# A change to a kernel

A Trainium2 kernel in raw Bass. Each change is traced through the code before it is run; then its result is given, and at the end why.

## The inputs

From the reference program:

~~~python
D_MODEL = 1024
BATCH = 1
SEQ = 512
DEPTH = 2
CHUNK = 64
N_MIXERS = 2
EPS = 1e-6
SSD_EXPAND = 2
SSD_D_INNER = SSD_EXPAND * D_MODEL
SSD_HEAD_DIM = 64
SSD_N_HEADS = SSD_D_INNER // SSD_HEAD_DIM
SSD_N_GROUPS = 8
SSD_HEADS_PER_GROUP = SSD_N_HEADS // SSD_N_GROUPS
SSD_D_STATE = 128
SSD_CONV_W = 4
SSD_BC_DIM = SSD_N_GROUPS * SSD_D_STATE
SSD_CONV_DIM = SSD_D_INNER + 2 * SSD_BC_DIM
SSD_IN_DIM = SSD_D_INNER + SSD_CONV_DIM + SSD_N_HEADS
SC_WIDTH = D_MODEL
SC_CONV_W = 3
FFN_HIDDEN = 2816
FFN_CONV_W = 3
N_SSD_LAYERS = (DEPTH + 1) // 2
N_SC_LAYERS = DEPTH // 2
kernel_name = "hybrid_ssd_shortconv_convffn_sandwich"
_drawn_inputs = setup_inputs
def setup_inputs(seed: int = 0) -> dict:
    key = jax.random.key(seed)
    ks = jax.random.split(key, 20)
    f32 = jnp.float32
    nrm = lambda k, shape, s: jax.random.normal(k, shape, f32) * s
    x = jax.random.normal(ks[0], (BATCH, SEQ, D_MODEL), f32)
    gains = lambda k: 1.0 + nrm(k, (DEPTH, D_MODEL), 0.02)
    dt0 = jnp.exp(jax.random.uniform(ks[8], (N_SSD_LAYERS, SSD_N_HEADS), f32,
                                     np.float32(np.log(1e-3)), np.float32(np.log(1e-1))))
    return {
        "x": x,
        "mix_pre_g": gains(ks[1]),
        "mix_post_g": gains(ks[2]),
        "ffn_pre_g": gains(ks[3]),
        "ffn_post_g": gains(ks[4]),
        "ssd_w_in": nrm(ks[5], (N_SSD_LAYERS, D_MODEL, SSD_IN_DIM), D_MODEL ** -0.5),
        "ssd_conv_w": nrm(ks[6], (N_SSD_LAYERS, SSD_CONV_W, SSD_CONV_DIM), SSD_CONV_W ** -0.5),
        "ssd_conv_b": nrm(ks[7], (N_SSD_LAYERS, SSD_CONV_DIM), 0.01),
        "ssd_dt_bias": dt0 + jnp.log(-jnp.expm1(-dt0)),
        "ssd_A_log": jnp.log(jax.random.uniform(ks[9], (N_SSD_LAYERS, SSD_N_HEADS), f32, 1.0, 16.0)),
        "ssd_D": 1.0 + nrm(ks[10], (N_SSD_LAYERS, SSD_N_HEADS), 0.1),
        "ssd_norm_w": 1.0 + nrm(ks[11], (N_SSD_LAYERS, SSD_D_INNER), 0.02),
        "ssd_w_out": nrm(ks[12], (N_SSD_LAYERS, SSD_D_INNER, D_MODEL), SSD_D_INNER ** -0.5),
        "sc_w_in": nrm(ks[13], (N_SC_LAYERS, D_MODEL, 3 * SC_WIDTH), D_MODEL ** -0.5),
        "sc_conv_w": nrm(ks[14], (N_SC_LAYERS, SC_CONV_W, SC_WIDTH), SC_CONV_W ** -0.5),
        "sc_w_out": nrm(ks[15], (N_SC_LAYERS, SC_WIDTH, D_MODEL), SC_WIDTH ** -0.5),
        "ffn_w_up": nrm(ks[16], (DEPTH, D_MODEL, 2 * FFN_HIDDEN), D_MODEL ** -0.5),
        "ffn_conv_w": nrm(ks[17], (DEPTH, FFN_CONV_W, FFN_HIDDEN), FFN_CONV_W ** -0.5),
        "ffn_conv_b": nrm(ks[18], (DEPTH, FFN_HIDDEN), 0.01),
        "ffn_w_down": nrm(ks[19], (DEPTH, FFN_HIDDEN, D_MODEL), FFN_HIDDEN ** -0.5),
    }
def setup_inputs(seed=0):
    import zlib
    import numpy as np
    out = dict(_drawn_inputs(seed))
    spreads = {}
    factors = {'ffn_post_g': 3.155, 'ssd_conv_b': 3.454, 'ffn_conv_b': 6.286}
    for name, (base, spread) in spreads.items():
        noise = np.random.default_rng([zlib.crc32(name.encode()), seed]).standard_normal(out[name].shape)
        drawn = base * np.exp(spread * noise) if base else spread * noise
        out[name] = __import__('jax').numpy.asarray(drawn.astype(out[name].dtype))
    for name, factor in factors.items():
        out[name] = (out[name] * factor).astype(out[name].dtype)
    return out
~~~

## The kernel

This version passes the check below. Parts that the changes do not touch are left out, as marked.

~~~python
from contextlib import ExitStack, contextmanager
import concourse.bass as bass
from concourse import mybir
F32 = mybir.dt.float32
F32R = mybir.dt.float32r
ALU = mybir.AluOpType
ACT = mybir.ActivationFunctionType
P = 128
EPS = 1e-6
KT = 8
class Tally:
    def __init__(self):
        self.start, self.count, self.per, self.i = 0, 0, 0, None
    def now(self):
        n = self.start + self.count
        return n if self.i is None else self.i * self.per + n
    def up(self, n=1):
        self.count += n
        return self.now()
@contextmanager
def turns(engine, first, end, per):
    for t in per:
        t.start, t.count = t.start + t.count - first * per[t], 0
    with engine.Fori(first, end) as i:
        for t, n in per.items():
            t.i, t.per = i, n
        yield i
        for n, t in enumerate(per):
            assert t.count == t.per, (n, t.count, t.per)
    for t in per:
        t.start, t.count, t.i = t.start + end * t.per, 0, None
def build(nc, x, mix_pre_g, mix_post_g, ffn_pre_g, ffn_post_g, ssd_w_in, ssd_conv_w, ssd_conv_b,
          ssd_dt_bias, ssd_A_log, ssd_D, ssd_norm_w, ssd_w_out, sc_w_in, sc_conv_w, sc_w_out,
          ffn_w_up, ffn_conv_w, ffn_conv_b, ffn_w_down, out):
    _, T, D = x.shape
    C = T // P
    DT = D // P
    DEPTH = mix_pre_g.shape[0]
    INNER = ssd_norm_w.shape[1]
    IT = INNER // P
# ... lines 41 to 45 left out
    HD = P // HX
    STATE = P
    SSD_CW = ssd_conv_w.shape[1]
    CONV_T = ssd_conv_w.shape[2] // P
    W = sc_conv_w.shape[2]
    WT = W // P
    HIDDEN = ffn_conv_b.shape[1]
# ... lines 53 to 58 stand in the diff
    def col_ssd_w(tap, t):
        return 0, tap * CONV_T + t
# ... lines 61 to 63 left out
    def col_gain(which, layer, k):
        return 1, GAINS + which * DEPTH * DT + layer * DT + k
    NORM_W = GAINS + 4 * DEPTH * DT
    MIX_PRE, MIX_POST, FFN_PRE, FFN_POST = range(4)
# ... lines 68 to 88 left out
    w_in = ssd_w_in[0].rearrange("(k p) n -> p k n", p=P)
# ... lines 90 to 94 left out
    AT_X, AT_B = INNER, 2 * INNER
# ... lines 96 to 99 left out
    with ctx:
        def sb(name, shape, dt=F32, stack=ctx):
            return stack.enter_context(nc.sbuf_tensor(name, shape, dt))
        def sem(name):
            return ctx.enter_context(nc.semaphore(name))
        bank = [ctx.enter_context(nc.psum_tensor(f"bank{n}", [P, 512], F32)) for n in range(8)]
        xs = sb("xs", [P, DT, T])
        h_hi, h_lo = sb("h_hi", [P, DT, T], F32R), sb("h_lo", [P, DT, T], F32R)
        w_raw = sb("w_raw", [P, 2, KT, P])
# ... lines 109 to 115 stand in the diff
        with ExitStack() as start:
            x_tok = sb("x_tok", [P, C, D], stack=start)
            xn_tok = sb("xn_tok", [P, C, D], stack=start)
# ... lines 119 to 135 left out
        with ExitStack() as small:
            sb("under", [P, 2 * IT * T + 2 * C * HEADS + IT], stack=small)
            wdt_raw = sb("wdt_raw", [P, DT, HEADS], stack=small)
            wdt_hi, wdt_lo = sb("wdt_hi", [P, DT, P], F32R, small), sb("wdt_lo", [P, DT, P], F32R, small)
# ... lines 140 to 144 left out
        with ExitStack() as rest:
            hid_hi, hid_lo = sb("hid_hi", [P, FT, T], F32R, rest), sb("hid_lo", [P, FT, T], F32R, rest)
            m = sb("m", [P, DT, T], stack=rest)
            cpad = sb("cpad", [P, CW - 1 + T], stack=rest)
# ... lines 149 to 154 stand in the diff
        acs_stored, acs_landed, out_stored = sem("acs_stored"), sem("acs_landed"), sem("out_stored")
        w_hi_done, w_lo_done, unit_done = sem("w_hi_done"), sem("w_lo_done"), sem("unit_done")
        consts_done, x_squared, r_tok_root, r_tok_done = (sem(n) for n in ("consts_done", "x_squared", "r_tok_root", "r_tok_done"))
        xn_ready = sem("xn_ready")
        xn_done, x_turned, pages_turned, par_done = (sem(n) for n in ("xn_done", "x_turned", "pages_turned", "par_done"))
# ... lines 160 to 166 stand in the diff
            sem(n) for n in ("x_tok_turned", "xdt_done", "states_mm", "prev0_done", "state_step"))
# ... lines 168 to 179 stand in the diff
            lo = Tally()
            def load(src, kt=KT, slot=0, free=True):
                n = lo.up()
                if free:
                    sp.wait_ge(w_lo_done, n - 2)
# ... lines 185 to 190 stand in the diff
            sp.dma_start(wdt_raw[:], w_in[:, :, AT_DT:AT_DT + HEADS]).then_inc(small_landed, 16)
            sp.dma_start(a_log_b[:], ssd_A_log[0].partition_broadcast(P)).then_inc(small_landed, 16)
# ... lines 193 to 199 stand in the diff
                    sp.wait_ge(acs_tok_done, 1)
                sp.wait_ge(exps_done, EXPS * g + (1 - EXPS))
                sp.dma_start(acs_b[:], acs_dram[bass.ds(g * HG - HG, HG), :].partition_broadcast(P)).then_inc(acs_landed, 16)
# ... lines 203 to 212 left out
            for layer in range(DEPTH):
# ... lines 214 to 220 left out
                with turns(sp, 1, FT + 1, {lo: 2}) as t:
                    for n in range(2):
                        load(w_up[layer][:, :, bass.ds(t * P + (n * HIDDEN - P), P)], slot=n)
                with turns(sp, 1, DT // 2 + 1, {lo: 6}) as i:
                    for n in range(6):
# ... lines 226 to 241 stand in the diff
                               pattern=[[-1, P]], channel_multiplier=1).then_inc(consts_done, 1)
            pool.affine_select(out=tri[:], in_=ones[:], compare_op=ALU.is_ge, fill=0.0, base=0,
# ... lines 244 to 265 stand in the diff
            sq, conv, silu, acc_n, gate_n = Tally(), Tally(), Tally(), Tally(), Tally()
            xd, mm_norm, side = Tally(), Tally(), Tally()
            def split(kt=KT):
                slot = hi.count % 2
                n = hi.up()
                act.wait_ge(raw_landed[slot], 16 * lands[slot].up())
                if units.i is not None or units.now() > 0:
                    act.wait_ge(unit_done, units.now())
                nc.scalar.activation(w_hi[:, slot, 0:kt, :], w_raw[:, slot, 0:kt, :], ACT.Copy).then_inc(w_hi_done, 1)
            def unit_ends(kt=KT):
                units.up()
                if kt:
                    split(kt)
                else:
                    act.wait_ge(unit_done, units.now())
# ... lines 281 to 283 left out
            def square_of(src, n, ahead=1):
                act.wait_ge(summed, sq.up() - ahead)
                nc.scalar.activation(square[:, n % 2, :], src, ACT.Square).then_inc(squared, 1)
            def root(n):
                act.wait_ge(norm_mm, mm_norm.up())
                nc.scalar.activation(rms_tok[:], bank[6][:, 0:C], ACT.Sqrt, bias=eps[:], scale=1.0 / n).then_inc(root_done, 1)
# ... lines 290 to 301 stand in the diff
            last.then_inc(par_done, 1)
            act.wait_ge(small_landed, 64)
# ... lines 304 to 310 stand in the diff
            split()
            act.wait_ge(dt_row_mm, 1)
            nc.scalar.copy(dt_row[:], bank[7][0:HEADS, :]).then_inc(dt_row_done, 1)
# ... lines 314 to 320 left out
            act.wait_ge(acs_mm, 1)
            nc.scalar.copy(acs_row[:], bank[7][0:HEADS, :]).then_inc(acs_row_done, 1)
# ... lines 323 to 334 stand in the diff
                nc.scalar.copy(pad[:, f % 2, SSD_CW - 1:], u)
                nc.scalar.activation(feat[:, f, :], u, ACT.Identity, bias=one(col_ssd_b(page_tile)),
                                     scale=one(col_ssd_w(SSD_CW - 1, page_tile))).then_inc(evicted, 1)
# ... lines 338 to 345 left out
            with turns(act, 0, GROUPS, per(6) | {conv: 12, seg: 1, bt: 2, st: 2, yst: 8, sq: 2, exps: EXPS}) as g:
# ... lines 347 to 350 left out
                for j in range(XG):
                    for h in range(HX):
                        rows = slice(h * HD, (h + 1) * HD)
# ... lines 354 to 374 left out
                unit_ends()
                for j in range(XG):
                    act.wait_ge(y_step, yst.up(4))
# ... lines 378 to 387 stand in the diff
                        keep_row(r_post[:])
                    act.wait_ge(m_done, md.up())
                    square_of(m[:, bass.ds(2 * o + j, 1), :], j)
# ... lines 391 to 416 stand in the diff
                        unit_ends()
                    act.wait_ge(side_step, side.up(2))
                    nc.scalar.activation(hid_hi[:, bass.ds(2 * t + j, 1), :], gated[:], ACT.Copy).then_inc(hid_hi_done, 1)
            def ffn_down(o, last):
                for j in range(2):
                    unit_ends(DOWN[2])
                    unit_ends(0 if last and j else DOWN[0])
                    act.wait_ge(unit_done, units.now() + 1)
                    square_of(bank[4 + j][:], j)
                    nc.scalar.copy(m[:, bass.ds(2 * o + j, 1), :], bank[4 + j][:]).then_inc(m_done, 1)
                    md.up()
# ... lines 428 to 434 stand in the diff
                            unit_ends()
                            if first and j == 0:
                                root(D)
                                keep_row(r_pre[:])
                            act.wait_ge(gate_in, gate_n.up())
                            nc.scalar.activation(acc[:], cpad[:, CW - 1:], ACT.Copy,
                                                 scale=one(col_sc_w(CW - 1, 2 * i + j))).then_inc(acc_done, 1)
# ... lines 442 to 448 left out
                    with turns(act, 0, DT // 4, per(4) | {md: 4, sq: 4}) as i:
                        for j in range(4):
                            act.wait_ge(unit_done, units.now() + 1)
                            square_of(bank[j][:], j)
# ... lines 453 to 468 stand in the diff
        @block.vector
# ... lines 470 to 476 stand in the diff
                nc.vector.tensor_tensor(w_lo[:, slot, 0:kt, :], w_raw[:, slot, 0:kt, :],
                                        w_hi[:, slot, 0:kt, :].bitcast(F32), ALU.subtract).then_inc(w_lo_done, 1)
            def unit_ends(kt=KT):
                units.up()
                if kt:
                    split(kt)
            def rstd(kept):
                dve.wait_ge(root_done, roots.up())
                nc.vector.reciprocal(rms_tok[:], rms_tok[:]).then_inc(rstd_done, 1)
                if kept:
                    dve.wait_ge(row_done, rows.up())
                else:
                    dve.wait_ge(row_mm, roots.now())
            for c in range(C):
                dve.wait_ge(r_tok_root, c + 1)
# ... lines 492 to 501 stand in the diff
                                               in1=h_hi[:, k, :].bitcast(F32), op0=ALU.mult, op1=ALU.subtract).then_inc(h_lo_done, 1)
            split()
# ... lines 504 to 514 left out
            nc.vector.memset(pad[:, :, 0:SSD_CW - 1], 0.0).then_inc(pads_done, 1)
            dve.wait_ge(small_landed, 64)
            for h in range(HX):
                nc.vector.tensor_copy(d_col[h * HD:(h + 1) * HD, :], d_b[h * HD:(h + 1) * HD, :].rearrange("p (t h) -> p h t", h=HX)[:, h, :])
# ... lines 519 to 524 stand in the diff
            def conv(f, page_tile):
                if f >= 2:
                    unit_ends()
                dve.wait_ge(evicted, ev.up())
                for tap in range(SSD_CW - 1):
                    if tap:
                        dve.wait_ge(conv_step, cs.now())
                    nc.vector.scalar_tensor_tensor(out=feat[:, f, :], in0=pad[:, f % 2, tap:tap + T],
                                                   scalar=one(col_ssd_w(tap, page_tile)), in1=feat[:, f, :],
                                                   op0=ALU.mult, op1=ALU.add).then_inc(conv_step, 1)
                    cs.up()
            def by_head(ap):
# ... lines 537 to 543 stand in the diff
                dve.wait_ge(scan_done, sd.now())
                sd.up()
                for h in range(HG):
                    for c in range(C):
                        span = slice(c * P, (c + 1) * P)
# ... lines 549 to 591 left out
                for j in range(XG):
# ... lines 593 to 600 left out
                    nc.vector.tensor_tensor(feat[:, 2 + j, :], feat[:, 2 + j, :], z_act[:, j, :], ALU.mult).then_inc(y_step, 1)
                    ys.up()
                for j in range(XG):
                    dve.wait_ge(y_hi_done, yh.up())
# ... lines 605 to 615 stand in the diff
                                            ALU.mult).then_inc(m_done, 1)
                    mdn.up()
                    if not (first and j == 0):
                        unit_ends()
# ... lines 620 to 655 stand in the diff
                dve.wait_ge(acc_done, ac.up())
                for tap in range(CW - 1):
                    if tap:
                        dve.wait_ge(conv_step, cs.now())
                    nc.vector.scalar_tensor_tensor(out=acc[:], in0=cpad[:, tap:tap + T], scalar=one(cols(tap)), in1=acc[:],
                                                   op0=ALU.mult, op1=ALU.add).then_inc(conv_step, 1)
                    cs.up()
            def low_hidden(t):
                dve.wait_ge(hid_hi_done, hd.up())
# ... lines 665 to 706 stand in the diff
                    st2.up()
                    low_hidden(2 * i + j)
# ... lines 709 to 716 stand in the diff
                            unit_ends()
                    mdn.up(DT)
                else:
# ... lines 720 to 727 stand in the diff
                    for n in range(6):
                        unit_ends(DOWN[(n + 2) % 3])
# ... lines 730 to 735 left out
        def _(pe):
            lo, sm, sqs, hl, rs = (Tally() for _ in range(5))
            def three(dst, wh, wl, xh, xl, start, stop):
# ... lines 739 to 745 stand in the diff
                    if by_tile:
# ... lines 747 to 752 stand in the diff
                for k in range(KT):
                    pe.wait_ge(h_lo_done, hl.up())
                    for slot, dst in enumerate((dst0, dst1)):
                        last = three(dst, w_hi[:, slot, k, :], w_lo[:, slot, k, :], h_hi[:, k, :], h_lo[:, k, :], k == 0, k == KT - 1)
                        if k == KT - 1:
# ... lines 758 to 768 stand in the diff
                for c in range(C):
                    last = nc.tensor.transpose(bank[7][:, c * P:(c + 1) * P], rms_tok[:, c:c + 1].to_broadcast([P, P]), ident[:])
                last.then_inc(row_mm, 1)
            pe.wait_ge(consts_done, 4)
            pe.wait_ge(params_landed, 16 * N_PARAM)
            for n in range(4):
# ... lines 775 to 783 stand in the diff
            ev, si, bt, mk, xd, ss = (Tally() for _ in range(6))
            def group_unit(n):
                ev.up()
# ... lines 787 to 797 stand in the diff
                last = nc.tensor.transpose(bank[6][:, c * HEADS:(c + 1) * HEADS], dt_row[:, c * P:(c + 1) * P], ident[0:HEADS, 0:HEADS])
            last.then_inc(dt_mm, 1)
# ... lines 800 to 805 left out
            nc.tensor.matmul(bank[6][:, 0:C * HEADS], tri[:], a_tok[:], start=True, stop=True).then_inc(acs_mm, 1)
# ... lines 807 to 813 stand in the diff
            pe.wait_ge(acs_row_done, 1)
            nc.tensor.transpose(bank[7][:, 0:P], ident[:], ident[:]).then_inc(scan_done, 1)
            def group(last_group):
# ... lines 817 to 819 left out
                for c in range(C):
                    span = slice(c * P, (c + 1) * P)
# ... lines 822 to 875 left out
            with turns(pe, 1, DT // 2, {lo: 4}):
                out_proj(False)
# ... lines 878 to 886 stand in the diff
                for j in range(2):
                    for n, kt in enumerate(DOWN):
# ... lines 889 to 940 left out
~~~

## The check

Each version is built for the chip and then run in the instruction-level simulator with its race detector on. The run must end, and the outputs must be finite and agree with the reference within bounds. A version can fail by a data race, a semaphore race, a deadlock, NaN or inf, wrong values, a read of memory that it has not written, or a refusal by the build. The simulator fills memory that was never written with NaN and refuses most reads of bytes that still belong to an earlier tile.

## Change 1, to the kernel above

~~~diff
--- before.py
+++ after.py
@@ -53,6 +53,7 @@
     FT = HIDDEN // P
     CW = ffn_conv_w.shape[1]
     DOWN = [KT, KT, FT - 2 * KT]
+    HERE = DT // 2
     LATER = T - P
     EXPS = 3 + XG * HX
     assert (T, D, C, DT, DEPTH, IT, FT, HD, CW, SSD_CW) == (512, 1024, 4, 8, 2, 16, 22, 64, 3, 4)
@@ -109,7 +110,7 @@
         w_hi, w_lo = sb("w_hi", [P, 2, KT, P], F32R), sb("w_lo", [P, 2, KT, P], F32R)
         ident, ones, tri = sb("ident", [P, P]), sb("ones", [P, P]), sb("tri", [P, P])
         par = sb("par", [P, 4, P])
-        eps = sb("eps", [P, 1])
+        eps, unread = sb("eps", [P, 1]), sb("unread", [P, 1 + DEPTH])
         r_post, r_pre, r_pre2 = sb("r_post", [P, T]), sb("r_pre", [P, T]), sb("r_pre2", [P, T])
         square, total = sb("square", [P, 2, T]), sb("total", [P, T])
         rms_tok = sb("rms_tok", [P, C])
@@ -149,6 +150,8 @@
             acc, gated, side = sb("acc", [P, T], stack=rest), sb("gated", [P, T], stack=rest), sb("side", [P, 2, T], stack=rest)
         with ExitStack() as end:
             out_tok = sb("out_tok", [P, C, D], stack=end)
+        with ExitStack() as between:
+            squares = sb("squares", [P, DT, T], stack=between)
         x_landed = [sem(f"x_landed{c}") for c in range(C)]
         params_landed, small_landed = sem("params_landed"), sem("small_landed")
         raw_landed = [sem("raw_landed0"), sem("raw_landed1")]
@@ -160,7 +163,8 @@
         wdt_cleared, dt_row_mm, dt_row_done = sem("wdt_cleared"), sem("dt_row_mm"), sem("dt_row_done")
         dt_mm, dt_act, dt_vec, acs_mm, acs_row_done, acs_tok_done, wdt_split = (
             sem(n) for n in ("dt_mm", "dt_act", "dt_vec", "acs_mm", "acs_row_done", "acs_tok_done", "wdt_split"))
-        h_hi_done, h_lo_done, evicted, xs_done, pads_done = (sem(n) for n in ("h_hi_done", "h_lo_done", "evicted", "xs_done", "pads_done"))
+        h_hi_done, h_lo_done, evicted, pads_done = (sem(n) for n in ("h_hi_done", "h_lo_done", "evicted", "pads_done"))
+        xs_done = [sem("xs_done_even"), sem("xs_done_odd")]
         seg_done, exps_done, conv_step, silu_done = sem("seg_done"), sem("exps_done"), sem("conv_step"), sem("silu_done")
         cb_turned, b_tok_done, mask_step = sem("cb_turned"), sem("b_tok_done"), sem("mask_step")
         x_tok_turned, xdt_done, states_mm, prev0_done, state_step = (
@@ -168,12 +172,13 @@
         y_mm, y_step, y_hi_done, y_lo_done, scan_done = (sem(n) for n in ("y_mm", "y_step", "y_hi_done", "y_lo_done", "scan_done"))
         squared, summed, norm_mm, root_done, rstd_done, row_mm, row_done, pre2_done = (
             sem(n) for n in ("squared", "summed", "norm_mm", "root_done", "rstd_done", "row_mm", "row_done", "pre2_done"))
-        m_done, scaled_done, x_done = sem("m_done"), sem("scaled_done"), sem("x_done")
+        m_done, scaled_done, upper_scaled, x_done = (sem(n) for n in ("m_done", "scaled_done", "upper_scaled", "x_done"))
         gate_in, acc_done, side_step, hid_hi_done, hid_lo_done = (
             sem(n) for n in ("gate_in", "acc_done", "side_step", "hid_hi_done", "hid_lo_done"))
         out_turned, out_ready = sem("out_turned"), sem("out_ready")
         def one(page_col):
             return par[:, page_col[0], bass.ds(page_col[1], 1)]
+        SUM_AT, ROW_AT = 1, 5
         block = ctx.enter_context(nc.Block())
         @block.sync
         def _(sp):
@@ -185,6 +190,7 @@
                 sp.dma_start(w_raw[:, slot, 0:kt, :], src).then_inc(raw_landed[slot], 16)
             for c in range(C):
                 sp.dma_start(x_tok[:, c, :], x[0, c * P:(c + 1) * P, :]).then_inc(x_landed[c], 16)
+            load(w_in[:, :, AT_B:AT_B + P], slot=0, free=False)
             for n, page in enumerate(PAGES):
                 for at, src in page:
                     sp.dma_start(pages[at:at + src.shape[0], n, :], src).then_inc(params_landed, 16)
@@ -193,7 +199,8 @@
             sp.dma_start(dt_bias_b[:], ssd_dt_bias[0].partition_broadcast(P)).then_inc(small_landed, 16)
             sp.dma_start(d_b[:], ssd_D[0].partition_broadcast(P)).then_inc(small_landed, 16)
             def group_loads(g, first):
-                load(w_in[:, :, bass.ds(g * P + (AT_B - P), P)], slot=0, free=not first)
+                if not first:
+                    load(w_in[:, :, bass.ds(g * P + (AT_B - P), P)], slot=0)
                 load(w_in[:, :, bass.ds(g * P + (AT_C - P), P)], slot=1, free=not first)
                 if first:
                     sp.wait_ge(acs_stored, 16)
@@ -226,16 +233,16 @@
                         part = n % 3
                         load(w_down[layer][:, part * KT:part * KT + DOWN[part], bass.ds(i * (2 * P) + (n // 3 - 2) * P, P)],
                              DOWN[part], slot=n % 2)
-            for half in range(2):
-                sp.wait_ge(out_ready, (half + 1) * DT // 2)
-                cols = slice(half * D // 2, (half + 1) * D // 2)
+            for pair in range(DT // 2):
+                sp.wait_ge(out_ready, (pair + 1) * 2)
+                cols = slice(pair * 2 * P, (pair + 1) * 2 * P)
                 sp.dma_start(out[0].rearrange("(c p) n -> p c n", p=P)[:, :, cols], out_tok[:, :, cols]).then_inc(out_stored, 16)
-            sp.wait_ge(out_stored, 32)
+            sp.wait_ge(out_stored, 16 * (DT // 2))
         @block.gpsimd
         def _(pool):
+            pool.memset(eps[:], EPS).then_inc(consts_done, 1)
             for part in (wdt_hi, wdt_lo):
                 pool.memset(part[:].bitcast(F32)[:, :, HEADS:], 0.0).then_inc(wdt_cleared, 1)
-            pool.memset(eps[:], EPS).then_inc(consts_done, 1)
             pool.memset(ones[:], 1.0).then_inc(consts_done, 1)
             pool.wait_ge(consts_done, 2)
             pool.affine_select(out=ident[:], in_=ones[:], compare_op=ALU.is_equal, fill=0.0, base=0,
@@ -244,22 +251,36 @@
                                pattern=[[1, P]], channel_multiplier=-1).then_inc(consts_done, 1)
             done, sq = Tally(), Tally()
             norms = 0
-            for tiles in [IT, DT] + [DT, DT] * 3:
+            def clear():
                 if norms:
                     pool.wait_ge(norm_mm, norms)
                 pool.memset(total[:], 0.0).then_inc(summed, 1)
                 done.up()
-                def add(n):
-                    pool.wait_ge(squared, sq.up())
-                    pool.wait_ge(summed, done.now())
-                    pool.tensor_tensor(total[:], total[:], square[:, n, :], ALU.add).then_inc(summed, 1)
-                    done.up()
+            def add(src):
+                pool.wait_ge(squared, sq.up())
+                pool.wait_ge(summed, done.now())
+                pool.tensor_tensor(total[:].unsqueeze(1), total[:].unsqueeze(1), src, ALU.add).then_inc(summed, 1)
+                done.up()
+            for tiles in [IT] + [DT] * 4:
+                clear()
                 with turns(pool, 0, tiles // 2 - 1, {done: 2, sq: 2}):
-                    add(0)
-                    add(1)
-                add(0)
+                    add(square[:, 0:1, :])
+                    add(square[:, 1:2, :])
+                add(square[:, 0:1, :])
                 sq.up()
                 norms += 1
+                if norms == 1:
+                    continue
+                if norms < 8:
+                    clear()
+                pool.wait_ge(m_done, norms // 2 * DT)
+                pool.wait_ge(row_done, norms)
+                for k in range(HERE, DT):
+                    pool.tensor_tensor(m[:, k, :], m[:, k, :], r_post[:], ALU.mult).then_inc(upper_scaled, 1)
+                if norms < 8:
+                    with turns(pool, 0, DT, {done: 1, sq: 1}) as k:
+                        add(squares[:, bass.ds(k, 1), :])
+                    norms += 1
         @block.scalar
         def _(act):
             hi, lands, units = Tally(), [Tally(), Tally()], Tally()
@@ -290,12 +311,16 @@
             def keep_row(dst):
                 act.wait_ge(row_mm, mm_norm.now())
                 nc.scalar.copy(dst, bank[7][:]).then_inc(row_done, 1)
+            def load_roots(n):
+                nc.scalar.activation(unread[:, n:n + 1], eps[:], ACT.Sqrt)
             act.wait_ge(consts_done, 1)
+            load_roots(0)
             for c in range(C):
                 act.wait_ge(x_landed[c], 16)
                 nc.scalar.activation(xn_tok[:, c, :], x_tok[:, c, :], ACT.Square, accum_out=sum_sq[:, c:c + 1]).then_inc(x_squared, 1)
                 act.wait_ge(x_squared, c + 1)
                 nc.scalar.activation(r_tok[:, c:c + 1], sum_sq[:, c:c + 1], ACT.Sqrt, bias=eps[:], scale=1.0 / D).then_inc(r_tok_root, 1)
+            split()
             act.wait_ge(pages_turned, 1)
             for n in range(4):
                 last = nc.scalar.copy(par[:, n, 0:ROWS[n]], bank[6][:, n * P:n * P + ROWS[n]])
@@ -304,7 +329,6 @@
             act.wait_ge(wdt_cleared, 2)
             nc.scalar.activation(wdt_hi[:, :, 0:HEADS], wdt_raw[:], ACT.Copy).then_inc(wdt_split, 1)
             act.wait_ge(par_done, 1)
-            split()
             for k in range(DT):
                 act.wait_ge(xn_done, k + 1)
                 nc.scalar.activation(h_hi[:, k, :], bank[2 + k % 4][:], ACT.Copy, scale=one(col_gain(MIX_PRE, 0, k))).then_inc(h_hi_done, 1)
@@ -323,12 +347,14 @@
             act.wait_ge(acs_row_done, 1)
             act.dma_start(acs_dram, acs_row[:]).then_inc(acs_stored, 16)
             nc.scalar.copy(decay[:, 0, 0:1], eps[:]).then_inc(exps_done, 1)
-            for k in range(DT):
+            unit_ends()
+            for k in range(0, DT, 2):
                 act.wait_ge(x_turned, k + 1)
-                nc.scalar.copy(xs[:, k, :], bank[4 + k % 2][:]).then_inc(xs_done, 1)
+                nc.scalar.copy(xs[:, k, :], bank[4][:]).then_inc(xs_done[0], 1)
             act.wait_ge(pads_done, 1)
             def conv_in(page_tile, f):
-                unit_ends()
+                if f:
+                    unit_ends()
                 if f >= 2:
                     act.wait_ge(conv_step, conv.now() + (f - 1) * (SSD_CW - 1))
                 u = mm_of(f)
@@ -378,10 +404,12 @@
                     nc.scalar.activation(y_hi[:, bass.ds(g * XG + j, 1), :], feat[:, 2 + j, :], ACT.Copy,
                                          scale=one(col_norm_w(g * XG + j))).then_inc(y_hi_done, 1)
                     square_of(feat[:, 2 + j, :], j, ahead=0)
+                unit_ends()
             md = Tally()
             def out_proj(o, first):
                 for j in range(2):
-                    unit_ends()
+                    if not (first and j == 0):
+                        unit_ends()
                     unit_ends()
                     if first and j == 0:
                         root(INNER)
@@ -391,26 +419,34 @@
             out_proj(0, True)
             with turns(act, 1, DT // 2, per(4) | {md: 2, sq: 2}) as o:
                 out_proj(o, False)
-            def boundary(layer, which):
+            def boundary(n, pre):
                 root(D)
-                with turns(act, 0, DT // 2, {xd: 2, sq: 2}) as i:
+                act.wait_ge(scaled_done, (n - 1) * HERE + 1)
+                keep_row(r_post[:])
+                if not pre:
+                    return
+                with turns(act, 0, DT // 2, {xd: 2}) as i:
                     for n in range(2):
                         k = 2 * i + n
                         act.wait_ge(x_done, xd.up())
-                        act.wait_ge(summed, sq.up() - 1)
                         nc.scalar.activation(h_hi[:, bass.ds(k, 1), :], xs[:, bass.ds(k, 1), :], ACT.Copy,
-                                             scale=one(col_gain(which, layer, k))).then_inc(h_hi_done, 1)
-                        nc.scalar.activation(square[:, n, :], xs[:, bass.ds(k, 1), :], ACT.Square).then_inc(squared, 1)
+                                             scale=one(col_gain(*pre, k))).then_inc(h_hi_done, 1)
+                        nc.scalar.activation(squares[:, bass.ds(k, 1), :], xs[:, bass.ds(k, 1), :], ACT.Square).then_inc(squared, 1)
+                sq.up(DT + 1)
             def ffn_up(layer, t, first):
+                if first:
+                    unit_ends()
+                    unit_ends()
+                    root(D)
+                    keep_row(r_pre[:])
                 for j in range(2):
-                    unit_ends()
-                    if first and j == 0:
+                    if not first:
                         unit_ends()
-                        root(D)
-                        keep_row(r_pre[:])
                     act.wait_ge(gate_in, gate_n.up())
                     nc.scalar.activation(acc[:], cpad[:, CW - 1:], ACT.Identity, bias=one(col_ffn_b(layer, 2 * t + j)),
                                          scale=one(col_ffn_w(layer, CW - 1, 2 * t + j))).then_inc(acc_done, 1)
+                    if first and j == 0:
+                        unit_ends()
                     act.wait_ge(conv_step, conv.up(CW - 1))
                     nc.scalar.activation(acc[:], acc[:], ACT.Silu).then_inc(silu_done, 1)
                     if not (first and j == 0):
@@ -428,7 +464,7 @@
                     unit_ends(0 if last and j else DOWN[1])
             for layer in range(DEPTH):
                 if layer == 1:
-                    boundary(1, MIX_PRE)
+                    boundary(2, (MIX_PRE, 1))
                     def sc_in(i, first):
                         for j in range(2):
                             unit_ends()
@@ -453,16 +489,17 @@
                             nc.scalar.copy(m[:, bass.ds(4 * i + j, 1), :], bank[j][:]).then_inc(m_done, 1)
                             md.up()
                             unit_ends()
-                boundary(layer, FFN_PRE)
+                boundary(2 * layer + 1, (FFN_PRE, layer))
                 ffn_up(layer, 0, True)
                 with turns(act, 1, FT // 2, per(4) | {gate_n: 2, conv: 4, side: 4}) as t:
                     ffn_up(layer, t, False)
+                load_roots(1 + layer)
                 last_turn = 1 if layer == DEPTH - 1 else 0
                 with turns(act, 0, DT // 2 - last_turn, per(6) | {md: 2, sq: 2}) as o:
                     ffn_down(o, False)
                 if last_turn:
                     ffn_down(DT // 2 - 1, True)
-            root(D)
+            boundary(4, None)
             for k in range(DT):
                 act.wait_ge(out_turned, k + 1)
                 nc.scalar.copy(out_tok[:, :, k * P:(k + 1) * P], bank[k % 4][:].rearrange("p (c l) -> p c l", l=P)).then_inc(out_ready, 1)
@@ -470,7 +507,8 @@
         def _(dve):
             lo, units = Tally(), Tally()
             ev, cs, hh, xdn, roots, rows = (Tally() for _ in range(6))
-            scaled, mdn = Tally(), Tally()
+            scaled, upper, mdn = Tally(), Tally(), Tally()
+            taken = Tally()
             def split(kt=KT):
                 slot = lo.count % 2
                 dve.wait_ge(w_hi_done, lo.up())
@@ -492,10 +530,10 @@
                 nc.vector.reciprocal(r_tok[:, c:c + 1], r_tok[:, c:c + 1]).then_inc(r_tok_done, 1)
                 dve.wait_ge(r_tok_done, c + 1)
                 nc.vector.tensor_scalar(xn_tok[:, c, :], x_tok[:, c, :], r_tok[:, c:c + 1], None, ALU.mult).then_inc(xn_ready, 1)
+            split()
             dve.wait_ge(wdt_split, 1)
             nc.vector.tensor_tensor(wdt_lo[:, :, 0:HEADS], wdt_raw[:], wdt_hi[:, :, 0:HEADS].bitcast(F32), ALU.subtract).then_inc(wdt_split, 1)
             dve.wait_ge(par_done, 1)
-            split()
             for k in range(DT):
                 dve.wait_ge(h_hi_done, hh.up())
                 nc.vector.scalar_tensor_tensor(out=h_lo[:, k, :], in0=bank[2 + k % 4][:], scalar=one(col_gain(MIX_PRE, 0, k)),
@@ -519,6 +557,10 @@
             dve.wait_ge(acs_mm, 2)
             nc.vector.tensor_copy(acs_tok[:].rearrange("p c h -> p (c h)"), bank[6][:, 0:C * HEADS]).then_inc(acs_tok_done, 1)
             dve.wait_ge(acs_tok_done, 1)
+            unit_ends()
+            for k in range(1, DT, 2):
+                dve.wait_ge(x_turned, k + 1)
+                nc.vector.tensor_copy(xs[:, k, :], bank[5][:]).then_inc(xs_done[1], 1)
             al, sd, ex, cb, ms, xt, st, p0, ss, ym, ys, yh = (Tally() for _ in range(12))
             ex.up()
             sd.up()
@@ -537,7 +579,6 @@
                 return ap.rearrange("p (h e) -> p h e", e=HD)
             with turns(dve, 0, GROUPS, {lo: 6, units: 6, ev: 6, cs: 12, al: 1, sd: 1, ex: EXPS, cb: 1, ms: 2, xt: 2,
                                         st: 2, p0: 1, ss: 4, ym: 2, ys: 8, yh: 2}) as g:
-                unit_ends()
                 dve.wait_ge(acs_landed, 16 * al.up())
                 nc.vector.tensor_tensor(decay[:], acs_b[:].rearrange("p h (c l) -> p h c l", l=P)[:, :, 0:C - 1, P - 1],
                                         acs_tok[:, 0:C - 1, bass.ds(g * HG, HG)].rearrange("p c h -> p h c"), ALU.subtract)
@@ -605,11 +646,11 @@
                     nc.vector.scalar_tensor_tensor(out=y_lo[:, bass.ds(g * XG + j, 1), :], in0=feat[:, 2 + j:3 + j, :],
                                                    scalar=one(col_norm_w(g * XG + j)), in1=y_hi[:, bass.ds(g * XG + j, 1), :].bitcast(F32),
                                                    op0=ALU.mult, op1=ALU.subtract).then_inc(y_lo_done, 1)
+                unit_ends()
             def out_proj(o, first):
                 for j in range(2):
                     unit_ends()
                     if first and j == 0:
-                        unit_ends()
                         rstd(True)
                     dve.wait_ge(unit_done, units.now() + (0 if first and j == 0 else 1))
                     nc.vector.tensor_tensor(m[:, bass.ds(2 * o + j, 1), :], bank[j][:].unsqueeze(1), r_post[:].unsqueeze(1),
@@ -620,36 +661,37 @@
             out_proj(0, True)
             with turns(dve, 1, DT // 2, {lo: 4, units: 4, mdn: 2}) as o:
                 out_proj(o, False)
-            def scale(i):
-                nc.vector.tensor_tensor(side[:], m[:, bass.ds(2 * i, 2), :], bank[7][:].unsqueeze(1).to_broadcast([P, 2, T]),
-                                        ALU.mult).then_inc(scaled_done, 1)
-            def residual(i, layer, which):
-                dve.wait_ge(scaled_done, scaled.up())
-                for n in range(2):
-                    nc.vector.scalar_tensor_tensor(out=xs[:, bass.ds(2 * i + n, 1), :], in0=side[:, n:n + 1, :],
-                                                   scalar=one(col_gain(which, layer, 2 * i + n)), in1=xs[:, bass.ds(2 * i + n, 1), :],
-                                                   op0=ALU.mult, op1=ALU.add).then_inc(x_done, 1)
-                    xdn.up()
-            def low(i, layer, which):
-                for n in range(2):
-                    dve.wait_ge(h_hi_done, hh.up())
-                    nc.vector.scalar_tensor_tensor(out=h_lo[:, bass.ds(2 * i + n, 1), :], in0=xs[:, bass.ds(2 * i + n, 1), :],
-                                                   scalar=one(col_gain(which, layer, 2 * i + n)),
-                                                   in1=h_hi[:, bass.ds(2 * i + n, 1), :].bitcast(F32),
-                                                   op0=ALU.mult, op1=ALU.subtract).then_inc(h_lo_done, 1)
+            def scale(k, row):
+                nc.vector.tensor_tensor(side[:, k % 2, :], m[:, k, :], row, ALU.mult).then_inc(scaled_done, 1)
+            def residual(k, layer, which):
+                if k < HERE:
+                    dve.wait_ge(scaled_done, scaled.up())
+                else:
+                    dve.wait_ge(upper_scaled, upper.up())
+                nc.vector.scalar_tensor_tensor(out=xs[:, k, :], in0=side[:, k % 2, :] if k < HERE else m[:, k, :],
+                                               scalar=one(col_gain(which, layer, k)), in1=xs[:, k, :],
+                                               op0=ALU.mult, op1=ALU.add).then_inc(x_done, 1)
+                xdn.up()
+            def low(k, layer, which):
+                dve.wait_ge(h_hi_done, hh.up())
+                nc.vector.scalar_tensor_tensor(out=h_lo[:, k, :], in0=xs[:, k, :], scalar=one(col_gain(which, layer, k)),
+                                               in1=h_hi[:, k, :].bitcast(F32), op0=ALU.mult, op1=ALU.subtract).then_inc(h_lo_done, 1)
             def boundary(post, pre):
                 rstd(False)
                 dve.wait_ge(m_done, mdn.now())
-                scale(0)
-                with turns(dve, 0, DT // 2 - 1, {scaled: 1, xdn: 2} | ({hh: 2} if pre else {})) as i:
-                    residual(i, *post)
-                    dve.wait_ge(x_done, xdn.now())
-                    scale(i + 1)
+                scale(0, bank[7][:])
+                residual(0, *post)
+                dve.wait_ge(row_done, rows.up())
+                scale(1, r_post[:])
+                for k in range(1, DT):
+                    if k + 1 < HERE:
+                        dve.wait_ge(x_done, xdn.now())
+                        scale(k + 1, r_post[:])
+                    residual(k, *post)
                     if pre:
-                        low(i, *pre)
-                residual(DT // 2 - 1, *post)
+                        low(k - 1, *pre)
                 if pre:
-                    low(DT // 2 - 1, *pre)
+                    low(DT - 1, *pre)
             hd, ac, sl, st2 = Tally(), Tally(), Tally(), Tally()
             sl.up(4 * GROUPS)
             def conv_taps(cols):
@@ -665,42 +707,46 @@
                 nc.vector.tensor_tensor(hid_lo[:, bass.ds(t, 1), :], gated[:].unsqueeze(1), hid_hi[:, bass.ds(t, 1), :].bitcast(F32),
                                         ALU.subtract).then_inc(hid_lo_done, 1)
             def ffn_up(layer, t, first):
+                if first:
+                    unit_ends()
+                    unit_ends()
+                    rstd(True)
                 for j in range(2):
-                    unit_ends()
-                    if first and j == 0:
+                    dve.wait_ge(unit_done, taken.up())
+                    nc.vector.tensor_tensor(cpad[:, CW - 1:], bank[2 * j][:], r_pre[:], ALU.mult).then_inc(gate_in, 1)
+                    if not (first and j == 1):
                         unit_ends()
-                        rstd(True)
-                    dve.wait_ge(unit_done, units.now())
-                    nc.vector.tensor_tensor(cpad[:, CW - 1:], bank[2 * j][:], r_pre[:], ALU.mult).then_inc(gate_in, 1)
                     conv_taps(lambda tap: col_ffn_w(layer, tap, 2 * t + j))
+                    dve.wait_ge(unit_done, taken.up())
+                    nc.vector.tensor_tensor(side[:, 0, :], bank[2 * j + 1][:], r_pre[:], ALU.mult).then_inc(side_step, 1)
                     if not (first and j == 0):
                         unit_ends()
-                    dve.wait_ge(unit_done, units.now())
-                    nc.vector.tensor_tensor(side[:, 0, :], bank[2 * j + 1][:], r_pre[:], ALU.mult).then_inc(side_step, 1)
                     dve.wait_ge(side_step, st2.up())
                     dve.wait_ge(silu_done, sl.up())
                     nc.vector.tensor_tensor(gated[:], side[:, 0, :], acc[:], ALU.mult).then_inc(side_step, 1)
                     st2.up()
                     low_hidden(2 * t + j)
             def sc_in(i, first):
+                if first:
+                    unit_ends()
+                    unit_ends()
+                    rstd(True)
+                    nc.vector.tensor_tensor(r_pre2[:], r_pre[:], r_pre[:], ALU.mult).then_inc(pre2_done, 1)
+                    dve.wait_ge(pre2_done, 1)
                 for j in range(2):
-                    unit_ends()
-                    if first and j == 0:
-                        unit_ends()
-                        rstd(True)
-                        nc.vector.tensor_tensor(r_pre2[:], r_pre[:], r_pre[:], ALU.mult).then_inc(pre2_done, 1)
-                        dve.wait_ge(pre2_done, 1)
-                    dve.wait_ge(unit_done, units.now())
+                    dve.wait_ge(unit_done, taken.up())
                     nc.vector.tensor_tensor(side[:, 0, :], bank[3 * j][:], r_pre2[:], ALU.mult).then_inc(side_step, 1)
-                    dve.wait_ge(side_step, st2.up())
                     if not (first and j == 0):
                         unit_ends()
-                    dve.wait_ge(unit_done, units.now())
+                    dve.wait_ge(side_step, st2.up())
+                    dve.wait_ge(unit_done, taken.up())
                     nc.vector.tensor_tensor(cpad[:, CW - 1:], side[:, 0, :], bank[3 * j + 1][:], ALU.mult).then_inc(gate_in, 1)
+                    if not (first and j == 0):
+                        unit_ends()
                     conv_taps(lambda tap: col_sc_w(tap, 2 * i + j))
-                    unit_ends()
-                    dve.wait_ge(unit_done, units.now())
+                    dve.wait_ge(unit_done, taken.up())
                     nc.vector.tensor_tensor(side[:, 0, :], bank[3 * j + 2][:], r_pre[:], ALU.mult).then_inc(side_step, 1)
+                    unit_ends()
                     dve.wait_ge(side_step, st2.up())
                     dve.wait_ge(conv_step, cs.now())
                     nc.vector.tensor_tensor(gated[:], side[:, 0, :], acc[:], ALU.mult).then_inc(side_step, 1)
@@ -709,8 +755,9 @@
             for layer in range(DEPTH):
                 if layer == 1:
                     boundary((0, FFN_POST), (1, MIX_PRE))
+                    taken.count += units.now() - taken.now()
                     sc_in(0, True)
-                    with turns(dve, 1, WT // 2, {lo: 6, units: 6, cs: 4, ac: 2, hd: 2, st2: 6}) as i:
+                    with turns(dve, 1, WT // 2, {lo: 6, units: 6, taken: 6, cs: 4, ac: 2, hd: 2, st2: 6}) as i:
                         sc_in(i, False)
                     with turns(dve, 0, DT // 4, {lo: 4, units: 4}):
                         for j in range(4):
@@ -720,8 +767,9 @@
                     nc.vector.memset(cpad[:, 0:CW - 1], 0.0).then_inc(pads_done, 1)
                     dve.wait_ge(pads_done, 2)
                 boundary((layer, MIX_POST), (layer, FFN_PRE))
+                taken.count += units.now() - taken.now()
                 ffn_up(layer, 0, True)
-                with turns(dve, 1, FT // 2, {lo: 4, units: 4, cs: 4, ac: 2, hd: 2, st2: 4, sl: 2}) as t:
+                with turns(dve, 1, FT // 2, {lo: 4, units: 4, taken: 4, cs: 4, ac: 2, hd: 2, st2: 4, sl: 2}) as t:
                     ffn_up(layer, t, False)
                 last_turn = 1 if layer == DEPTH - 1 else 0
                 with turns(dve, 0, DT // 2 - last_turn, {lo: 6, units: 6}):
@@ -739,7 +787,7 @@
                 nc.tensor.matmul(dst, wh, xh, start=start, stop=False)
                 nc.tensor.matmul(dst, wl, xh, start=False, stop=False)
                 return nc.tensor.matmul(dst, wh, xl, start=False, stop=stop)
-            def unit(dst, in_hi, in_lo, kt=KT, k0=0, start=True, stop=True, by_tile=None):
+            def unit(dst, in_hi, in_lo, kt=KT, k0=0, start=True, stop=True, by_tile=None, behind={}):
                 slot = lo.count % 2
                 pe.wait_ge(w_lo_done, lo.up())
                 for k in range(kt):
@@ -747,6 +795,8 @@
                         pe.wait_ge(by_tile[0], by_tile[1] + k + 1)
                     last = three(dst, w_hi[:, slot, k, :], w_lo[:, slot, k, :], in_hi[:, k0 + k, :], in_lo[:, k0 + k, :],
                                  start and k == 0, stop and k == kt - 1)
+                    if k in behind:
+                        behind[k]()
                 last.then_inc(unit_done, 1)
             def two_units(dst0, dst1):
                 pe.wait_ge(w_lo_done, lo.up(2))
@@ -758,11 +808,17 @@
                             last.then_inc(unit_done, 1)
             def norm_sum(tiles):
                 pe.wait_ge(summed, sm.up(tiles))
+                for c in range(C):
+                    nc.tensor.matmul(bank[6][:, c:c + 1], total[:, c * P:(c + 1) * P], ones[:, 0:1], start=True, stop=False)
                 pe.wait_ge(squared, sqs.up(tiles))
                 for c in range(C):
-                    span = slice(c * P, (c + 1) * P)
-                    nc.tensor.matmul(bank[6][:, c:c + 1], total[:, span], ones[:, 0:1], start=True, stop=False)
-                    last = nc.tensor.matmul(bank[6][:, c:c + 1], square[:, 1, span], ones[:, 0:1], start=False, stop=True)
+                    last = nc.tensor.matmul(bank[6][:, c:c + 1], square[:, 1, c * P:(c + 1) * P], ones[:, 0:1], start=False, stop=True)
+                last.then_inc(norm_mm, 1)
+            def norm_sum_pre():
+                sqs.up(DT)
+                pe.wait_ge(summed, sm.up(DT + 1))
+                for c in range(C):
+                    last = nc.tensor.matmul(bank[6][:, c:c + 1], total[:, c * P:(c + 1) * P], ones[:, 0:1], start=True, stop=True)
                 last.then_inc(norm_mm, 1)
             def norm_row():
                 pe.wait_ge(rstd_done, rs.up())
@@ -775,9 +831,14 @@
                 last = nc.tensor.transpose(bank[6][:, n * P:n * P + ROWS[n]], pages[0:ROWS[n], n, :], ident[0:ROWS[n], 0:ROWS[n]])
             last.then_inc(pages_turned, 1)
             pe.wait_ge(xn_ready, C)
+            def dt_product(k):
+                pe.wait_ge(h_lo_done, hl.up())
+                return three(bank[7][:], wdt_hi[:, k, :], wdt_lo[:, k, :], h_hi[:, k, :], h_lo[:, k, :], k == 0, k == DT - 1)
             for k in range(DT):
+                if k == 4:
+                    pe.wait_ge(wdt_split, 2)
                 if k >= 4:
-                    pe.wait_ge(h_lo_done, k - 3)
+                    dt_product(k - 4)
                 for c in range(C):
                     last = nc.tensor.transpose(bank[2 + k % 4][:, c * P:(c + 1) * P], xn_tok[:, c, k * P:(k + 1) * P], ident[:])
                 last.then_inc(xn_done, 1)
@@ -787,11 +848,9 @@
                 if ev.i is not None or ev.now() > 2:
                     pe.wait_ge(evicted, ev.now() - 2)
                 unit(bank[n % 2][:], h_hi, h_lo)
+            for k in range(DT - 4, DT):
+                last = dt_product(k)
             pe.wait_ge(par_done, 1)
-            pe.wait_ge(wdt_split, 2)
-            pe.wait_ge(h_lo_done, hl.up(DT))
-            for k in range(DT):
-                last = three(bank[7][:], wdt_hi[:, k, :], wdt_lo[:, k, :], h_hi[:, k, :], h_lo[:, k, :], k == 0, k == DT - 1)
             last.then_inc(dt_row_mm, 1)
             pe.wait_ge(dt_row_done, 1)
             for c in range(C):
@@ -807,7 +866,7 @@
             group_unit(1)
             for k in range(DT):
                 if k >= 2:
-                    pe.wait_ge(xs_done, k - 1)
+                    pe.wait_ge(xs_done[k % 2], k // 2)
                 for c in range(C):
                     last = nc.tensor.transpose(bank[4 + k % 2][:, c * P:(c + 1) * P], x_tok[:, c, k * P:(k + 1) * P], ident[:])
                 last.then_inc(x_turned, 1)
@@ -878,9 +937,7 @@
             def up_proj(banks, first):
                 if first:
                     two_units(bank[0][:], bank[1][:])
-                    norm_sum(DT)
-                    unit(bank[2][:], h_hi, h_lo)
-                    norm_row()
+                    unit(bank[2][:], h_hi, h_lo, behind={SUM_AT: norm_sum_pre, ROW_AT: norm_row})
                 for n in range(3 if first else 0, banks):
                     unit(bank[n][:], h_hi, h_lo)
             def down_proj(first):
~~~

### Trace

1. Inventory, in diff order.
- `HERE` = 4; `unread` [P,3].
- `squares` [P,8,512] in a new stack `between`.
- `xs_done` becomes two semaphores; new `upper_scaled`; `SUM_AT, ROW_AT = 1, 5`.
- SP: the AT_B load moves before the pages; the output is stored in four column pairs.
- Pool: eps memset goes first; `clear`/`add` rewritten; pool scales m[4..7] and sums `squares`.
- ACT: `load_roots`, earlier `split()`, even xs copies, `unit_ends` moved, `boundary` writes `squares`.
- DVE: odd xs copies, per-tile `scale`/`residual`/`low`, `taken` tally in `ffn_up` and `sc_in`.
- PE: `behind` callbacks, `norm_sum` in two loops, `norm_sum_pre`, `dt_product` interleaved into bank 7, xs waits by parity.

2. Does `squares` collide with other tiles? `end` has closed, so `squares` (16 KiB) starts where `hid_hi` (22 × 2 KiB) starts and covers hid_hi tiles 0..7. ACT writes it only after `x_done`. That follows the post norm, whose `norm_mm` PE issues after the projection matmuls have read hid_hi. The next hid_hi write is in `ffn_up` or `sc_in`, after `root(D)` has waited for the pre norm's `norm_mm`, and PE waited `summed` for all eight adds. Closed by `pe.wait_ge(summed, sm.up(DT + 1))`.

3. Do the pool counts agree? The norms run as follows. `[IT]` gives norms = 1 and `continue`. The next pass clears, ends at 2, and clears again. It waits `m_done` 8 and `row_done` 2, scales four tiles, adds eight squares, and reaches 3. The later scaling passes wait at norms 4, 6 and 8, with `m_done` 16, 24 and 32. ACT's `keep_row` calls number 1 (out_proj), 2 (boundary), 3 (up), 4, 5, 6, 7 and 8. These match. `summed` grows by 8 for a DT norm and 9 for a pre norm; ACT uses `sq.up(DT + 1)` and PE `sm.up(DT + 1)`. `squared` grows by 8 in both. No cycle appears: pool's clear waits for `norm_mm` 2, which needs only the earlier adds.

4. Is m[4..7] scaled while ACT still squares it? Pool waits `row_done` = norms. ACT raises that after `root`, whose `norm_mm` needed all eight `squared`. The squares have therefore been taken. DVE reads after `upper_scaled`.

5. Do ACT and DVE collide on bank 7? DVE's `scale(0, bank[7][:])` raises `scaled_done`; ACT waits for `(n - 1) * HERE + 1`. Each boundary makes scales 0, 1, 2 and 3, so four, and boundary 2 waits for 5. ACT therefore reads bank 7 after DVE, and DVE reads `r_post` only after `row_done`.

6. Side slots: scale(2) rewrites side[0] at k=1 after `x_done` reaches xdn.now() = 1 within that boundary, so residual(0) is finished. scale(3) at k=2 waits for residual(1). These are ordered.

7. Unit counts in the first `ffn_up`. DVE: two before `rstd`, one in j=0 after the gate, none after the j=0 side, none after the j=1 gate, one after the j=1 side: four. ACT: two, one after the first acc, then one in j=1: four. `taken` is set to units.now() before `ffn_up`, and its four increments name banks 0, 1, 2 and 3. For the groups, the `unit_ends` taken from the start of each turn now stands before the loop and at its end; the last trip supplies the one removed from out_proj. Six per turn still holds.

8. Startup. eps is the first `consts_done`, so ACT's wait for 1 covers `load_roots(0)`. The early AT_B load fills slot 0 with free=False; for g=1 the old expression gave AT_B too. `wdt_split` 2 is waited before `dt_product(0)`. Its bank 7 chain starts at k=0 and stops at k=7; the transposes between its pieces use banks 2..5, so nothing clears bank 7's bits.

9. xs by parity: k=2 waits xs_done[0] ≥ 1, k=3 waits xs_done[1] ≥ 1, k=7 waits 3. Banks 4 and 5 are protected inside the loop. PE's later first writes to bank 5 stand in left-out lines and stay open.

10. `norm_sum`. Before, for each c, the `total` matmul with start=True was followed at once by the `square[:, 1]` matmul with start=False on the same column. Now:
- loop A: c=0..3, `bank[6][:, c:c + 1]`, start=True, stop=False
- wait `squared`
- loop B: c=0..3, same columns, start=False, stop=True.

Does a start=True matmul spare its neighbours' open sums? All four columns lie in one 2 KiB bank, and each output covers all 128 partitions, so all four quadrants. The Trainium skill's PSUM page states that a first matmul clears the written bits of the whole bank over the quadrants written, not merely its own columns, and that data stay while bits go.

11. Bits by hand. A, c=0: bit {0}. c=1: clear all, bit {1}. c=2: bit {2}. c=3: bit {3}. Then B, c=0: bit 0 is clear, so the square tile's sum overwrites the total and sets bit 0. The same holds for c=1 and c=2. c=3: bit set, so it adds properly. Does anything in B restore the lost totals? No matmul recomputes them, and the start=False flags only add where a bit is set.

12. Size of the effect. For tokens 0..383 the first norm keeps only the last of 16 feature tiles, since pool's `total` holds the other 15. The mean square is near 1/16 of the true one, and `r_post` is about four times too large. In each DT norm one tile of eight remains, giving about 2.8 times. Tokens 384..511 are right in these sums. The final post norm of each sublayer has this fault too, so no later normalisation removes it: the last residual adds a branch about 2.8 times too big. All values stay positive under the root and finite, so no NaN arises.

13. `norm_sum_pre` has start=True and stop=True with one matmul per column; a neighbour's clearing touches bits only and nothing accumulates later. Running it inside `unit(bank[2])` at k=1 touches bank 6, and `norm_row` at k=5 touches bank 7, so bank 2's chain survives.

14. Weighing. The synchronisation traced holds: pool's in-place scaling closes by `row_done`, the aliasing of `squares` by `summed`. What remains open is bank 5's next writer, only possible. The lost totals in bank 6 are certain on every schedule, in all five calls of `norm_sum`, and nothing on the chip flags them. The forecast is finite outputs that disagree strongly with the reference for three quarters of the tokens.

Verdict before the run: it gives wrong values (chance of passing: 3 in 100).

### Result

The version failed with a data race.

~~~text
RaceCondition: Single-core race (core 0)
READ(w_hi) without proper synchronization with prior op WRITE(w_hi) which is Activation instruction #40, but this READ is only synchronized with Activation instructions through #39.
Prior Instruction I-786 : ACT Activation wait:S[unit_done]>=R[Activation_tmp_783] out=[dt.float32r@w_hi_set:[[2048, 128], [1, 1024]]] in=[dt.float32@w_raw_set:[[2048, 128], [1, 1024]], 0, 1, 0] func=ActivationFunctionType.Copy  update:S[w_hi_done]++1
Current Instruction I-3367 :  PE Matmult wait:S[w_lo_done]>=R[PE_tmp_3364] out=[dt.float32@bank0_set:[[512, 128], [1, 512]]] in=[dt.float32r@h_hi_set:[[4096, 128], [1, 512]], dt.float32r@w_hi_set:[[2048, 128], [1, 128]]] start_tensor_calc=True stop_tensor_calc=False tile_size=(128, 128) tile_position=(0, 0) 
~~~

## Trying a fix

The race is on `w_hi`: PE's matmul into `bank0` follows its `w_lo_done` wait, which covers Activation through #39, while Activation #40 (I-786) writes the slot being read. `turns` zeroes `count`. Both `split` functions take the slot from `count` alone. The new pre-loop `unit_ends()` makes three splits before the groups instead of two, so split 4 restarts at slot 0, not 1. It needs only units 1 and 2 done, while unit 3 still reads slot 0. DVE repeats the slip. Step 7 counted units, not parity. A repair can carry parity through `start`; every printed per-turn split count is even, so moving `unit_ends()` back is unnecessary. Separately, steps 10 and 11 show `norm_sum` losing sums in bank 6; each column's pair must stay adjacent.

~~~diff
--- before.py
+++ after.py
@@ -288,5 +288,5 @@
             xd, mm_norm, side = Tally(), Tally(), Tally()
             def split(kt=KT):
-                slot = hi.count % 2
+                slot = (hi.start + hi.count) % 2
                 n = hi.up()
                 act.wait_ge(raw_landed[slot], 16 * lands[slot].up())
@@ -511,5 +511,5 @@
             taken = Tally()
             def split(kt=KT):
-                slot = lo.count % 2
+                slot = (lo.start + lo.count) % 2
                 dve.wait_ge(w_hi_done, lo.up())
                 nc.vector.tensor_tensor(w_lo[:, slot, 0:kt, :], w_raw[:, slot, 0:kt, :],
@@ -811,6 +811,6 @@
                 for c in range(C):
                     nc.tensor.matmul(bank[6][:, c:c + 1], total[:, c * P:(c + 1) * P], ones[:, 0:1], start=True, stop=False)
-                pe.wait_ge(squared, sqs.up(tiles))
-                for c in range(C):
+                    if c == 0:
+                        pe.wait_ge(squared, sqs.up(tiles))
                     last = nc.tensor.matmul(bank[6][:, c:c + 1], square[:, 1, c * P:(c + 1) * P], ones[:, 0:1], start=False, stop=True)
                 last.then_inc(norm_mm, 1)
~~~

Split 4 now takes slot 1 after unit 2, and the turns alternate 1, 0, so each slot still lands three times per group. The three splits of the first `out_proj` restore even parity before its loop. In `norm_sum` only column 0's total precedes the `squared` wait, and each column closes before the next start clears the bank's bits. The remaining risk is a hidden fault in left-out lines, such as bank 5's next writer or the per-slot tallies. Chance of passing: 80 in 100.

The patched version passed the check.

The check found no race and no value outside the bounds in the simulator; the version was not run on a chip. One sentence of the try needs mending: PE's `w_lo_done` wait for the third unit covers ACT only through split 3. By the printed code, it is the wait on `evicted` before that unit that reaches further, to the eviction just before split 4, which fits #39. The patch cures the slot fault, but neither part was tested alone. The totals of columns 1 to 3 now wait for `squared`, giving up that part of the change. "each column's pair must stay adjacent" is too strong: by the written bits alone, starting only column 0 would also keep the sums. PE's `slot = lo.count % 2` in `unit` invites the same mend.

## Why change 1 failed

The rule comes from the code: `turns` zeroes `count` and carries the past in `start`, so a slot taken from `count` is right only if an even number of splits comes before the reset. Two splits before the group loop protected the passing kernel. A chip would be harmed: engines run independently, split 4 can overwrite weights that unit 3 still has to read, and on every schedule the fourth unit reads slot 1, which split 4 never filled (not run). In bank 6, the rule of steps 10 and 11 applies; adjacent pairs protected it before.

The trace in hindsight. Step 7 went wrong. It counted units and closed with "Six per turn still holds", but never took the slot index. It assumed a `unit_ends()` moved across the loop's edge is neutral if totals agree. `t.start, t.count = t.start + t.count - first * per[t], 0` beside `slot = hi.count % 2` would have shown it. The end-of-loop assert compares only `count` with `per`, so it passes. Step 14's "The synchronisation traced holds" goes too far for the same reason.

Steps 10 to 12 named another fault, the one in bank 6, resting on the Trainium skill's PSUM page. The patched version does not have it: each column's `start=True` sum is completed before the next column's start clears the bits. That fault was not what the checker reported, and no run tested it alone. The trace ranked it first because step 14 took the synchronisation to be sound; the run stopped at the race that step 7 missed.

To carry over. When a step of a double-buffered sequence is added before, or moved across the edge of, a loop whose helper resets its counter, recompute the slot as well as the semaphore total at the first trip: where the slot comes from the reset counter alone, an odd number of the writer's steps before the reset, against an even number of the reader's, puts the two on different slots.
